# A change to a kernel

A Trainium2 kernel in raw Bass. Each change is traced through the code before it is run; then its result is given, and at the end why.

## The inputs

From the reference program:

~~~python
D_MODEL = 2048
BATCH = 1
SEQ = 512
DEPTH = 1
DEC_BATCH = 8
DEC_SEQ = 1
PAST_LEN = 2048
PAGE_SIZE = 128
N_HEADS = 16
N_KV_HEADS = 2
HEAD_DIM = 64
GROUP = N_HEADS // N_KV_HEADS
ATTN_WIDTH = N_HEADS * HEAD_DIM
KV_WIDTH = N_KV_HEADS * HEAD_DIM
WINDOW = 128
BLOCK = WINDOW
ROPE_THETA = 10000.0
CONV_WIDTH = D_MODEL // 2
CONV_K = 3
D_FF = 5632
PLE_DIM = 256
RMS_EPS = 1e-6
IN_COLS = ATTN_WIDTH + 2 * KV_WIDTH + 3 * CONV_WIDTH + 2 * D_MODEL
kernel_name = "hybrid_swa_sink_shortconv_convffn_step"
_drawn_inputs = setup_inputs
def setup_inputs(seed: int = 0) -> dict:
    key = jax.random.key(seed)
    ks = jax.random.split(key, 26)
    f32 = jnp.float32
    def nrm(k, shape, scale=1.0):
        return jax.random.normal(k, shape, f32) * scale
    def gain(k):
        return 1.0 + 0.05 * jax.random.normal(k, (DEPTH, D_MODEL), f32)
    return {
        "x_prompt": nrm(ks[0], (BATCH, SEQ, D_MODEL)),
        "x_sample": nrm(ks[1], (DEC_BATCH, DEC_SEQ, D_MODEL)),
        "state_attn_k": nrm(ks[2], (DEPTH, DEC_BATCH, WINDOW, N_KV_HEADS, HEAD_DIM)),
        "state_attn_v": nrm(ks[3], (DEPTH, DEC_BATCH, WINDOW, N_KV_HEADS, HEAD_DIM)),
        "state_conv": nrm(ks[4], (DEPTH, DEC_BATCH, CONV_K - 1, CONV_WIDTH)),
        "state_ffn_conv": nrm(ks[5], (DEPTH, DEC_BATCH, CONV_K - 1, D_FF)),
        "p_prompt": nrm(ks[6], (DEPTH, BATCH, SEQ, PLE_DIM)),
        "p_sample": nrm(ks[7], (DEPTH, DEC_BATCH, DEC_SEQ, PLE_DIM)),
        "norm_mix_pre": gain(ks[8]),
        "norm_mix_post": gain(ks[9]),
        "norm_ffn_pre": gain(ks[10]),
        "norm_ffn_post": gain(ks[11]),
        "w_in": nrm(ks[12], (DEPTH, D_MODEL, IN_COLS), D_MODEL ** -0.5),
        "attn_sinks": nrm(ks[13], (DEPTH, N_HEADS), 0.5),
        "conv_w": nrm(ks[14], (DEPTH, CONV_K, CONV_WIDTH), CONV_K ** -0.5),
        "w_attn_branch": nrm(ks[15], (DEPTH, ATTN_WIDTH, D_MODEL), ATTN_WIDTH ** -0.5),
        "w_conv_branch": nrm(ks[16], (DEPTH, CONV_WIDTH, D_MODEL), CONV_WIDTH ** -0.5),
        "b_gate": nrm(ks[17], (DEPTH, 2, D_MODEL), 0.02),
        "w_o": nrm(ks[18], (DEPTH, D_MODEL, D_MODEL), D_MODEL ** -0.5),
        "w_ffn_up": nrm(ks[19], (DEPTH, D_MODEL, 2 * D_FF), D_MODEL ** -0.5),
        "ffn_conv_w": nrm(ks[20], (DEPTH, CONV_K, D_FF), CONV_K ** -0.5),
        "ffn_conv_b": nrm(ks[21], (DEPTH, D_FF), 0.02),
        "w_ffn_down": nrm(ks[22], (DEPTH, D_FF, D_MODEL), D_FF ** -0.5),
        "w_ple": nrm(ks[23], (DEPTH, PLE_DIM, D_MODEL), PLE_DIM ** -0.5),
        "w_ple_gate": nrm(ks[24], (DEPTH, D_MODEL, D_MODEL), D_MODEL ** -0.5),
    }
def setup_inputs(seed=0):
    import zlib
    import numpy as np
    out = dict(_drawn_inputs(seed))
    spreads = {}
    factors = {'attn_sinks': 8.0, 'b_gate': 8.0, 'ffn_conv_b': 5.062}
    for name, (base, spread) in spreads.items():
        noise = np.random.default_rng([zlib.crc32(name.encode()), seed]).standard_normal(out[name].shape)
        drawn = base * np.exp(spread * noise) if base else spread * noise
        out[name] = __import__('jax').numpy.asarray(drawn.astype(out[name].dtype))
    for name, factor in factors.items():
        out[name] = (out[name] * factor).astype(out[name].dtype)
    return out
~~~

## The kernel

This version passes the check below. Parts that the changes do not touch are left out, as marked.

~~~python
from contextlib import ExitStack
import concourse.bass as bass
from concourse import mybir
import numpy as np
P = 128
D = 2048
KD = D // P
TP, TS = 512, 8
T = TP + TS
HALF = T // 2
HD, NH, NKV, GRP = 64, 16, 2, 8
KA = NH * HD // P
# ... lines 13 to 18 left out
EPS = 1e-6
# ... lines 20 to 54 left out
C_MIXPRE, C_MIXPOST, C_FFNPRE, C_FFNPOST = 0, KD, 2 * KD, 3 * KD
C_CONVW = 4 * KD
C_BGATE = C_CONVW + 3 * KA
C_FCONVW = C_BGATE + 2 * KD
C_FCONVB = C_FCONVW + 3 * KF
NCHAN = C_FCONVB + KF
def build(nc, sstream, x_in, p_in, chan_in, sinkp_in, sinks_in, cstate_in, fstate_in,
# ... lines 62 to 65 left out
    with ExitStack() as ctx:
# ... lines 67 to 72 left out
        def at(name, shape, offset, dt=f32):
# ... lines 74 to 82 left out
        def sub(name, shape, dt=f32):
            t_ = at(name, shape, o[0], dt)
            o[0] += -(-int(np.prod(shape[1:])) // 8) * 32
            return t_
# ... lines 87 to 138 left out
        SR = 3 * 32 + GRP
# ... lines 140 to 159 left out
        y_sb = at("y_sb", [P, KD, T], r_g)
# ... lines 161 to 163 left out
        ge = sub("ge", [P, T])
# ... lines 165 to 178 left out
        nv_s = at("nv_s", [P, T], r_c)
# ... lines 180 to 186 left out
        chan = sub("chan", [P, NCHAN])
        ones = sub("ones", [P, P])
        rstd = sub("rstd", [P, T])
        sq_acc = at("sq_acc", [P, 2, HALF], o[0] - XB)
        fs_s = sub("fs_s", [P, KF, TS])
        ctail = sub("ctail", [P, KA, TS + 2])
# ... lines 193 to 198 stand in the diff
        q_scr = scratch("q_scr", [P, KA, T])
        a_scr = scratch("a_scr", [P, KA, T])
        b_scr = scratch("b_scr", [P, KA, T])
        g_scr = scratch("g_scr", [KD, P, 2, T])
        x_scr = scratch("x_scr", [P, KD, T])
        x2_scr = scratch("x2_scr", [P, KD, T])
        ple_scr = scratch("ple_scr", [P, KD, T])
        f_scr = scratch("f_scr", [7, P, KF // 2, HALF])
        pair = [ctx.enter_context(nc.psum_tensor(f"pair{i}", [P, 2, 512], f32)) for i in range(4)]
        bank = [pair[2][:, 0, :], pair[2][:, 1, :], pair[3][:, 0, :], pair[3][:, 1, :]]
        def both(i):
            return pair[i][:, :, 0:HALF]
        def two(ap):
            return ap.rearrange("p (h t) -> p h t", h=2)
# ... lines 213 to 222 left out
        def earlier(u, s=None):
# ... lines 224 to 244 left out
        PLE_S = len(SPLIT)
# ... lines 246 to 269 left out
        def x_tile(k):
            return raw4[:, 0:2, k, :] if k < KH else raw4[:, 2:4, k - KH, :]
# ... lines 272 to 276 left out
            return s if s < 3 else s - 3
        def f_tile(t):
            c = min(t // 16, 2)
            upper, k = divmod(t - 16 * c, DOWN_NK[c])
            return bool(upper), k, 8 * c + k
        def uppers(t):
# ... lines 283 to 288 stand in the diff
        def raw_of(s, j):
            if s == S_GATE and j in (0, 3, 5):
                k0, half = {0: (0, 0), 3: (KH, 0), 5: (KH, 1)}[j]
                return y_sb[:, k0:k0 + KH, half * HALF:(half + 1) * HALF]
            return slot_raw[HOLDS[s][j]]
        def b12_of(s):
            return y_sb[:, 0:KH, HALF:T] if s == S_GATE else slot_raw["12"]
# ... lines 296 to 303 left out
        def sem(name):
            return ctx.enter_context(nc.semaphore(name))
# ... lines 306 to 318 left out
        sum_ready = sem("sum_ready")
        xsq_summed = sem("xsq_summed")
        inv_ready = sem("inv_ready")
        rstd_ready = sem("rstd_ready")
        dve_step = sem("dve_step")
        pool_set = sem("pool_set")
# ... lines 325 to 395 left out
        u_late = sem("u_late")
        h2_rdy = sem("h2_rdy")
# ... lines 398 to 422 left out
        def _(sp):
# ... lines 424 to 442 left out
            def kv_piece(q, a, b, done):
                c = slice(a % KH * P, (a % KH + b - a) * P)
                sp.dma_start(s_raw[0][q][:, c], sstream[0, q, :, c]).then_inc(done, 16)
# ... lines 446 to 549 left out
            def x_store(c):
                sp.wait_ge(xn_rdy, 4 * c + 4)
                sp.dma_start(x_scr[:, 4 * c:4 * c + 4, :], y_sb[:, 4 * c:4 * c + 4, :])\
# ... lines 553 to 624 left out
            for c in range(4):
                sp.wait_ge(xn_rdy, KD + 4 * c + 4)
                sp.dma_start(x2_scr[:, 4 * c:4 * c + 4, :], y_sb[:, 4 * c:4 * c + 4, :])\
# ... lines 628 to 644 left out
        def _(pe):
            def quarter_of(k):
                return s_raw[0][k // KH], s_raw[0][2 + k // KH], slice(k % KH * P, (k % KH + 1) * P)
            def x_half(k, h):
                return raw4[:, 2 * (k // KH) + h, k % KH, :]
            def square_sum():
                pe.wait_ge(sq_added, KD - 1)
                for h in range(2):
                    mm = pe.matmul(pair[1][:, h, 0:HALF], ones[:, :],
                                   sqacc1[:, h * HALF:(h + 1) * HALF], start=True, stop=True)
                mm.then_inc(sum_ready, 1)
            pe.wait_ge(pool_set, 1)
            for n in range(9):
                pe.matmul(pair[0][:, 0, 0:P], ones[:, :], ones[:, :], start=True, stop=True)
            for k in range(KD):
# ... lines 660 to 662 left out
                for n, w in enumerate(quarter_of(k)[:2]):
# ... lines 664 to 667 left out
                    for h in range(2):
                        mm = pe.matmul(pair[2 + n][:, h, 0:HALF], w[:, quarter_of(k)[2]], x_half(k, h),
                                       start=k == 0, stop=k == KD - 1, skip_group_check=True)
                mm.then_inc(kv_used, 1)
            def rotate(r):
# ... lines 673 to 682 left out
                for h in range(2):
                    mm = pe.matmul(pair[2][:, h, 0:HALF], rotm[:, :],
                                   src[:, h * HALF:(h + 1) * HALF], start=True, stop=True)
                mm.then_inc(rope_rot, 1)
# ... lines 687 to 691 left out
            def sample_scores():
# ... lines 693 to 696 left out
                for g in range(NKV):
                    for n in range(TS):
                        r = 32 * (2 * g + n % 2)
                        mm = pe.matmul(bank[2 * g][r:r + GRP, (n // 2) * P:(n // 2 + 1) * P],
                                       q_s[HD * g:HD * g + HD, :, n],
                                       k_cache[HD * g:HD * g + HD, n, :], start=True, stop=True)
                    mm.then_inc(ss_ready, 1)
            def sample_turn():
                pe.wait_ge(ss_prob, 1)
                for n in range(TS // 2):
                    mm = pe.transpose(bank[1][:, n * SR:(n + 1) * SR], ss_sb[:, n, :],
                                      ident[0:SR, 0:SR])
                mm.then_inc(ss_turned, 1)
            def sample_values():
                pe.wait_ge(ss_copied, 1)
                for g in range(NKV):
                    for n in range(TS):
                        r = 32 * (2 * g + n % 2)
                        mm = pe.matmul(bank[0][HD * g:HD * g + HD, n * TS:(n + 1) * TS],
                                       v_cache[:, n, HD * g:HD * g + HD], pTs_sb[:, n // 2, r:r + GRP],
                                       start=True, stop=True)
                mm.then_inc(ss_out, 1)
            def scores(n):
# ... lines 720 to 725 left out
                for g in range(NKV):
                    for v in range(2):
                        mm = pe.matmul(bank[g][:, v * 256:(v + 1) * 256],
# ... lines 729 to 731 left out
                    mm.then_inc(sc_ready, 1)
            def turn(n):
# ... lines 734 to 736 left out
                for g in range(NKV):
                    for j in range(2):
                        for v in range(2):
                            mm = pe.transpose(bank[2 + g][:, j * 256 + v * P:j * 256 + (v + 1) * P],
                                              s_sb[:, 2 * g + v, j * P:(j + 1) * P], ident[:, :])
                    mm.then_inc(pT_ready, 1)
            def values(n):
                blk = n // 4
                pe.wait_ge(pT_out, 2 * n + 2)
                for g in range(NKV):
                    for j in range(2):
                        mm = pe.matmul(bank[2][HD * g:HD * g + HD, 0:256],
                                       v_tok[:, blk + j, HD * g:HD * g + HD],
                                       pT_sb[:, 2 * g + j, :], start=(j == 0), stop=(j == 1))
                mm.then_inc(pv_ready, 1)
            def between(u):
# ... lines 753 to 762 left out
                if u in TURN or u in ATT:
                    here[-1] = lambda: (turn(TURN[u]) if u in TURN else None,
# ... lines 765 to 767 left out
                if u == LAST:
                    here[4] = lambda: turn(ATT[u])
# ... lines 770 to 772 left out
            def bank_of(j, parity):
                a, b = banks[(parity, 3, parity, 2, parity, 3, parity)[j]]
                return pair[a][:, b, 0:HALF]
# ... lines 776 to 793 left out
            def x_sum(n):
                if n == 0:
                    pe.wait_ge(inv_ready, 2)
                pe.wait_ge(sq_ready, KD + n + 1)
                for h in range(2):
                    mm = pe.matmul(pair[2][:, h, 0:HALF], ones[:, :],
                                   sq_x[n % 7][:, h * HALF:(h + 1) * HALF],
                                   start=n == 0, stop=False, skip_group_check=True)
                mm.then_inc(xsq_summed, 1)
            def rest_of_sum():
                pe.wait_ge(sq_added, KD - 1 + KD - 7)
                for h in range(2):
                    mm = pe.matmul(pair[2][:, h, 0:HALF], ones[:, :],
# ... lines 807 to 812 stand in the diff
                if u:
                    for e in (c11_out, c12_out, c22_out, c21_out):
                        pe.wait_ge(e, u)
                for k in range(nk * 2):
                    pe.wait_ge((h_rdy, None, u_rdy, None, None, None, xn_rdy)[s],
                               (KD if s == S_GATE else 0) + (min(k + 1, KD - 2) if s == 2 else k + 1))
                    if s == 2 and k >= KD - 2:
                        pe.wait_ge(u_late, k - KD + 3)
                    for n, outs in enumerate((((0, 1), (1, 1)), ((0, 0), (1, 0)))):
                        q = 2 * n + k // KH
                        if k % KH == 0:
                            pe.wait_ge(s_rdy[r % 2][q], 16 * (r // 2 + 1))
                        for h in range(2):
                            src = (y_sb[:, k, h * HALF:(h + 1) * HALF] if s == S_GATE
                                   else x_half(k, h))
                            a, b = outs[h]
                            mm = pe.matmul(pair[a][:, b, 0:HALF],
                                           s_raw[r % 2][q][:, k % KH * P:(k % KH + 1) * P], src,
                                           start=k == 0, stop=k == nk * 2 - 1, skip_group_check=True)
                    if k >= 2:
                        mm.then_inc(v_used, 1)
                    if k in also:
                        also[k]()
            def raw_product(s, u, j, parity):
# ... lines 837 to 842 left out
                for h in range(2):
# ... lines 844 to 856 left out
                    for kk in range(kh):
                        k = h * kh + kk
                        if s == 1 and is_first(u) and j in (0, 3, 5):
                            pe.wait_ge(merged_ready, (k if j == 0 else KH + k) + 1)
                        mm = pe.matmul(out, w[:, kk * P:kk * P + P], src[:, k, :],
                                       start=j in (0, 1, 3) and k == 0, stop=k == nk - 1,
                                       skip_group_check=True)
# ... lines 864 to 870 stand in the diff
                for j in range(7):
                    if in_fp32(u, j):
                        raw_product(s, u, j, parity)
                    else:
                        split_product(s, u, j, parity, lambda h: (s_of(u, j, h) + 1, s_of(u, j, h) % 4))
            def second_unit(s):
                mixed_unit(s, SETS[s][0] + 1, 1)
            def split_product(s, u, j, parity, weights):
# ... lines 879 to 883 left out
                for h in range(2):
# ... lines 885 to 887 left out
                    for kk in range(kh):
                        k = h * kh + kk
                        for n, (wt, r) in enumerate(((v_hi, hi), (v_hi, lo), (v_lo, hi))):
                            mm = pe.matmul(out, wt[:, slot, kk * P:kk * P + P], r[:, k, :],
# ... lines 892 to 894 left out
                    mm.then_inc(v_used, 1)
# ... lines 896 to 913 left out
            def half_sum(count):
                pe.wait_ge(sq_h_added, count)
                for h in range(2):
                    mm = pe.matmul(pair[2][:, h, 0:HALF], ones[:, :], sq_acc[:, h, :],
                                   start=True, stop=True)
                mm.then_inc(sum_ready, 1)
            def ple_tile(t):
# ... lines 921 to 933 left out
                for kk in range(KP):
                    w = slice((2 * (t % 2) + kk) * P, (2 * (t % 2) + kk + 1) * P)
                    for n, (wt, r) in enumerate(((v_hi, p_hi), (v_hi, p_lo), (v_lo, p_hi))):
                        for h in range(2):
                            mm = pe.matmul(pair[acc][:, h, 0:HALF], wt[:, (PLE_S + i) % 4, w],
                                           r[:, kk, h * HALF:(h + 1) * HALF],
                                           start=kk == 0 and n == 0, stop=kk == KP - 1 and n == 2)
                mm.then_inc(v_used if t % 2 else ple_done, 1)
# ... lines 942 to 945 left out
            def branch_step(m, p, n):
# ... lines 947 to 954 left out
                for h in range(2):
                    pe.wait_ge(v_lo_rdy, 2 * m + (BR_S + h + 1))
                    slot = (BR_S + 2 * p + h) % 4
                    for kk in range(4):
# ... lines 959 to 961 left out
                        for i, (wt, r) in enumerate(((v_hi, br_hi(n, k)), (v_hi, br_lo[n][:, k, :]),
                                                     (v_lo, br_hi(n, k)))):
                            for half in range(2):
                                mm = pe.matmul(pair[2 + p][:, half, 0:HALF],
# ... lines 966 to 968 left out
                    mm.then_inc(v_used, 1)
# ... lines 970 to 981 left out
            for t in range(2, KD):
                ple_tile(t)
                if t >= 10:
                    x_sum(t - 10)
            pe.wait_ge(ple_free, KD)
            for s in range(2, S_GATE + 1):
# ... lines 988 to 994 stand in the diff
        def _(act):
            def warm(func, n):
# ... lines 997 to 1002 stand in the diff
            act.wait_ge(pool_set, 1)
            nc.scalar.activation(table_out[:, 6:7], ones[:, 0:1], ACT.Square)
            act.wait_ge(chan_ready, 16)
            for i, (a, b) in enumerate(X_PARTS):
                act.wait_ge(x_part[i], 16 if i < 2 or b % KH == 0 else 48)
                for k in range(a, b):
                    nc.scalar.activation(x_tile(k), two(x_raw[:, k, :]), ACT.Copy,
                                         scale=chan[:, C_MIXPRE + k:C_MIXPRE + k + 1]).then_inc(x_rdy, 1)
# ... lines 1011 to 1014 left out
            warm(ACT.Sqrt, 0)
            root(0)
            bias = chan[:, C_BGATE:C_BGATE + 2 * KD]
            nc.scalar.activation(bias, bias, ACT.Copy, scale=0.5).then_inc(bias_half, 1)
            warm(ACT.Exp, 1)
            def v_high(n):
# ... lines 1021 to 1033 left out
                nc.scalar.activation(v_hi[:, n % 4, 0:width], src, ACT.Copy,
                                     scale=0.5 if u == "br" else 1.0).then_inc(v_hi_rdy, 1)
            def o_high(s, j):
# ... lines 1037 to 1045 left out
                if s == 2 and j in (5, 6):
                    act.wait_ge(sum_ready, 3)
                if s == S_GATE and j == 6:
                    act.wait_ge(y_stored[0], 32)
                for h in range(2):
# ... lines 1051 to 1055 left out
                    else:
                        act.wait_ge((h_rdy, merged_ready, h2_rdy, None, None, None, xn_rdy)[s],
# ... lines 1058 to 1060 left out
            def copied(u, j, dst, done):
                act.wait_ge(v_used, h_of(u, j, 1) + 1)
                a, b = ((0, u % 2), (1, 1), (0, u % 2))[j]
                nc.scalar.activation(dst, pair[a][:, b, 0:HALF], ACT.Copy).then_inc(done, 1)
# ... lines 1065 to 1095 left out
            def plain_unit(s, d11, d12, d22, d21):
                u = SETS[s][0]
                early = 1 if s == 2 else 5
                for j in range(early):
                    o_high(s, j)
                act.wait_ge(v_used, h_of(u, 6, 1) + 1)
                for dst, (a, b), done in ((d11, (0, 1), c11_out), (d12, (1, 1), c12_out),
                                          (d22, (1, 0), c22_out), (d21, (0, 0), c21_out)):
                    if dst is not None:
                        nc.scalar.activation(dst, pair[a][:, b, 0:HALF], ACT.Copy).then_inc(done, 1)
                for j in range(early, 2 if s == 2 else 5):
                    o_high(s, j)
# ... lines 1108 to 1132 left out
            def by(s, evac, first=None, last=14):
                u0, n, _ = SETS[s]
                if early_split(s):
                    early_unit(s, first or evac)
                    unit(u0 + 1, evac, 18)
                else:
                    if u0 not in PLAIN:
                        first_unit(s, first or evac)
# ... lines 1141 to 1145 left out
            def y_square(u, m):
# ... lines 1147 to 1152 left out
                nc.scalar.activation(sq_h[:, (n if u < U_UP else n + 1) % 2, :],
                                     y_sb[:, 2 * i + t, half * HALF:(half + 1) * HALF],
                                     ACT.Square).then_inc(sq_h_rdy, 1)
            def y_evac(squares, copies):
                def evac(u, i):
# ... lines 1158 to 1160 left out
                    if copies and i == (0 if is_first(u) else 1):
                        copied(u, 0, y_sb[:, 2 * n, 0:HALF], r1_out)
                    if copies and i == 3:
                        copied(u, 1, y_sb[:, 2 * n + 1, HALF:T], r5_out)
                    if copies and i == 5:
                        copied(u, 2, y_sb[:, 2 * n, HALF:T], r2_out)
# ... lines 1167 to 1184 left out
            def sigmoid_g(u, n):
# ... lines 1186 to 1189 left out
                nc.scalar.activation(d_h[u % 2][:, n, :], d_h[u % 2][:, n, :], ACT.Tanh, scale=0.5,
                                     bias=chan[:, C_BGATE + KD * n + i:C_BGATE + KD * n + i + 1])\
# ... lines 1192 to 1215 left out
            def conv_first(m):
                for n in range(2):
# ... lines 1218 to 1221 left out
                    nc.scalar.activation(cv[n][:, 0:TP], d_h[(U_CONV + 3 * m + 1) % 2][:, n, 0:TP],
                                         ACT.Copy, scale=chan[:, c:c + 1]).then_inc(cv_tap, 1)
            def sample_scaled():
                act.wait_ge(ss_ready, 2)
                act.wait_ge(pool_set, 4)
                for r in (64, 96):
                    nc.scalar.activation(ss_sb[r:r + GRP, :, :],
                                         bank[2][r:r + GRP, :].rearrange("p (n s) -> p n s", n=TS // 2),
                                         ACT.Copy, scale=SCALE).then_inc(ss_scaled, 1)
# ... lines 1231 to 1271 left out
            plain_unit(0, d[:, 0, 0:HALF], d[:, 0, HALF:T], d[:, 1, HALF:T], d[:, 1, 0:HALF])
# ... lines 1273 to 1287 left out
            warm(ACT.Sqrt, 2)
# ... lines 1289 to 1297 left out
            def ple_evac(t):
# ... lines 1299 to 1304 left out
                nc.scalar.activation(two(ple_sb[:, t, :]), both((3, 1, 0)[t % 3]), ACT.Copy)\
                  .then_inc(ple_free, 1)
            def square_x(n):
# ... lines 1308 to 1314 left out
                nc.scalar.activation(sq_x[n % 7][:, :], y_sb[:, n, :], ACT.Square)\
                  .then_inc(sq_ready, 1)
            def raw_row(n):
                nc.scalar.activation(x_tile(n), two(y_sb[:, n, :]), ACT.Copy,
                                     scale=chan[:, C_FFNPRE + n:C_FFNPRE + n + 1]).then_inc(u_rdy, 1)
# ... lines 1320 to 1336 left out
            def gelu(t):
# ... lines 1338 to 1340 left out
                nc.scalar.activation(ge[:, :], fcv[:, :], ACT.Gelu_apprx_tanh,
                                     bias=chan[:, C_FCONVB + t:C_FCONVB + t + 1])\
                  .then_inc(gelu_ready, 1)
            def tap(t):
# ... lines 1345 to 1347 left out
                if t == 0:
                    act.wait_ge(u_late, 3)
                nc.scalar.activation(fcv[:, 0:TP], fzb[t % 2][:, 0:TP], ACT.Copy,
                                     scale=chan[:, C_FCONVW + t:C_FCONVW + t + 1]).then_inc(conv_tap, 1)
# ... lines 1352 to 1371 left out
            plain_unit(2, fzb[0][:, 2:2 + HALF], fzb[0][:, 2 + HALF:2 + T], g_half[0][:, :], None)
# ... lines 1373 to 1380 left out
            warm(ACT.Sqrt, 4)
# ... lines 1382 to 1418 left out
            plain_unit(S_GATE, d[:, 0, 0:HALF], d[:, 0, HALF:T], d[:, 1, HALF:T], d[:, 1, 0:HALF])
# ... lines 1420 to 1423 left out
        def _(dve):
            class Steps:
                k = 0
                def done(self, ins):
                    ins.then_inc(dve_step, 1)
                    self.k += 1
                def wait(self):
                    dve.wait_ge(dve_step, self.k)
            st = Steps()
            def invert(n):
                dst = nv_a if n == 0 else nv_s
                dve.wait_ge(sum_ready, n + 1)
                if n:
                    dve.wait_ge(rstd_ready, n)
                st.done(dve.tensor_scalar(two(dst[:, :]), both(2 if n else 1), 1.0 / D, EPS,
# ... lines 1439 to 1444 stand in the diff
                    ins = dve.tensor_tensor(sqacc1[:, :], sq_a[0][:, :], sq_a[1][:, :], ALU.add)
                else:
                    dve.wait_ge(sq_added, k - 1)
                    ins = dve.tensor_tensor(sqacc1[:, :], sqacc1[:, :], sq_a[k % 2][:, :], ALU.add)
                ins.then_inc(sq_added, 1)
            invert(0)
            def h_row(k):
                dve.wait_ge(kv_used, k + 1)
                dve.tensor_tensor(x_tile(k), x_tile(k), two(rstd[:, :]), ALU.mult).then_inc(h_rdy, 1)
            def states():
                dve.wait_ge(tab_ready, 16 * 8)
                for nb, wcol, state, dst in ((KA, C_CONVW, cst_sb, cs_s), (KF, C_FCONVW, fst_sb, fs_s)):
                    if nb == KF:
                        dve.wait_ge(state_done, 1)
                    for j, o_ in ((0, dst), (1, cst_tmp)):
                        st.done(dve.tensor_tensor(
                            o_[:, 0:nb, :], state[:, :, :, j],
                            chan[:, wcol + nb * j:wcol + nb * (j + 1)].unsqueeze(2)
                            .to_broadcast([P, nb, TS]), ALU.mult))
                    st.wait()
                    dve.tensor_tensor(dst[:, 0:nb, :], dst[:, 0:nb, :], cst_tmp[:, 0:nb, :],
                                      ALU.add).then_inc(state_done, 1)
            def kv_evac(n):
                dve.wait_ge(kv_used, KD)
                dve.tensor_tensor(two((k_in, vT_sb)[n][:, :]), both(2 + n), two(rstd[:, :]), ALU.mult)\
                   .then_inc(kv_out, 1)
            def sine(r):
# ... lines 1472 to 1476 left out
                dve.tensor_tensor(two(rope_s[:, :]), both(2), two(sin[:, :]), ALU.mult)\
                   .then_inc(rope_sin, 1)
            def cosine(r):
                src = d_h[(U_Q + r // 2) % 2][:, r % 2, :] if r < KA else k_in[:, :]
                dve.wait_ge(rope_rot, r + 1)
                dve.tensor_tensor(src, src, cos[:, :], ALU.mult).then_inc(rope_cos, 1)
            def turn_q(r):
# ... lines 1484 to 1487 left out
                dve.tensor_tensor(dst, src, rope_s[:, :], ALU.add).then_inc(rope_done, 1)
# ... lines 1489 to 1500 left out
            def per_row(col):
                return sm[:, col, :].unsqueeze(2).to_broadcast([SR, TS // 2, BLK])
            def sample_max():
                dve.wait_ge(ss_ready, 1)
                dve.wait_ge(pool_set, 4)
                for r in (0, 32):
                    st.done(dve.tensor_scalar(ss_sb[r:r + GRP, :, :],
                                              bank[0][r:r + GRP, :].rearrange("p (n s) -> p n s", n=TS // 2),
                                              SCALE, None, ALU.mult))
                st.wait()
                dve.wait_ge(ss_scaled, 2)
                st.done(dve.tensor_reduce(sm[:, 0, :], ss_sb[:, :, :], AX.X, ALU.max))
                st.wait()
                st.done(dve.tensor_scalar(sm[:, 0, :], sm[:, 0, :], sinks[0:SR, :], None, ALU.max))
                st.wait()
                dve.tensor_scalar(sm[:, 1, :], sm[:, 0, :], -1.0, sinks[0:SR, :], ALU.mult, ALU.add)\
# ... lines 1517 to 1519 left out
            def sample_prob():
                dve.wait_ge(ss_exp, 2)
                st.done(dve.tensor_reduce(sm[:, 3, :], ss_sb[:, :, :], AX.X, ALU.add))
                st.wait()
                st.done(dve.tensor_tensor(sm[:, 3, :], sm[:, 3, :], sm[:, 2, :], ALU.add))
                st.wait()
                st.done(dve.reciprocal(sm[:, 4, :], sm[:, 3, :]))
                st.wait()
                dve.tensor_tensor(ss_sb[:, :, :], ss_sb[:, :, :], per_row(4), ALU.mult)\
# ... lines 1529 to 1539 left out
            def masked(n, g):
# ... lines 1541 to 1545 left out
                for v in range(2):
                    h = 2 * g + v
                    ins = dve.tensor_tensor_reduce(
                        s_sb[:, h, :], bank[g][:, v * 256:(v + 1) * 256], mask_blk[:, :],
                        SCALE, -3.0e38, ALU.add, ALU.max, small[:, 0, h:h + 1])
                st.done(ins)
            def shifts(n):
                st.wait()
                w = n % 4
                sk = sinkp[:, 4 * w:4 * w + 4]
                st.done(dve.tensor_tensor(small[:, 0, 0:4], small[:, 0, 0:4], sk, ALU.max))
                st.wait()
                st.done(dve.tensor_scalar(small[:, 1, 0:4], small[:, 0, 0:4], -1.0, None, ALU.mult))
                st.wait()
                dve.tensor_tensor(small[:, 2, 0:4], sk, small[:, 0, 0:4], ALU.subtract)\
                   .then_inc(m_ready, 1)
            def probabilities(n):
                dve.wait_ge(e_ready, n + 1)
                st.done(dve.tensor_tensor(small[:, 3, 0:4], small[:, 3, 0:4], small[:, 4, 0:4],
                                          ALU.add))
                st.wait()
                st.done(dve.reciprocal(small[:, 5, 0:4], small[:, 3, 0:4]))
                st.wait()
                dve.tensor_tensor(s_sb[:, :, :], s_sb[:, :, :],
                                  small[:, 5, 0:4].unsqueeze(2).to_broadcast([P, 4, 2 * BLK]),
                                  ALU.mult).then_inc(prob_ready, 1)
            def z_of(m):
                return d_h[(U_CONV + 3 * m + 1) % 2]
            def conv_z(m, n):
# ... lines 1575 to 1578 left out
                dve.tensor_tensor(z, z, d_h[(u + 1) % 2][:, n, :], ALU.mult).then_inc(z_rdy, 1)
            def conv_w(tap, j):
                return chan[:, C_CONVW + KA * tap + j:C_CONVW + KA * tap + j + 1]
            def conv_tap1(m, n):
# ... lines 1583 to 1586 left out
                st.done(dve.scalar_tensor_tensor(out=c[:, 1:TP], in0=z[:, 0:TP - 1], scalar=conv_w(1, j),
                                                 in1=c[:, 1:TP], op0=ALU.mult, op1=ALU.add))
                st.done(dve.scalar_tensor_tensor(out=c[:, TP:T], in0=z[:, TP:T], scalar=conv_w(2, j),
                                                 in1=cs_s[:, j, :], op0=ALU.mult, op1=ALU.add))
                dve.tensor_copy(ctail[:, j, :], z[:, TP - 2:T])
            def conv_tap0(m, n):
                j = 2 * m + n
                z, c = z_of(m)[:, n, :], cv[n]
                st.wait()
                dve.scalar_tensor_tensor(out=c[:, 2:TP], in0=z[:, 0:TP - 2], scalar=conv_w(0, j),
                                         in1=c[:, 2:TP], op0=ALU.mult, op1=ALU.add).then_inc(cv_rdy, 1)
            def conv_b(m, n):
# ... lines 1599 to 1603 left out
                dve.tensor_tensor(d, d, cv[n][:, :], ALU.mult).then_inc(b_rdy, 1)
# ... lines 1605 to 1608 left out
            def v_low(n):
# ... lines 1610 to 1615 left out
                if SPLIT[n][0] == "br":
                    ins = dve.scalar_tensor_tensor(out=v_lo[:, n % 4, 0:width], in0=src, scalar=0.5,
                                                   in1=high, op0=ALU.mult, op1=ALU.subtract)
                else:
                    ins = dve.tensor_tensor(v_lo[:, n % 4, 0:width], src, high, ALU.subtract)
# ... lines 1621 to 1627 left out
            def s1(u, h):
# ... lines 1629 to 1639 left out
                dve.tensor_tensor(w_src(u, 1, h), quarter(u, 2, h), quarter(u, 3, h), ALU.add)\
# ... lines 1641 to 1706 left out
            def x_bank(u):
                return pair[0][:, u % 2, 0:HALF]
            y_bank, z_bank = pair[1][:, 0, 0:HALF], pair[1][:, 1, 0:HALF]
            def first_unit(s, evac):
# ... lines 1711 to 1721 left out
                both_halves(s4, u)
                both_halves(t4, s)
                both_halves(s1, u + 1)
                both_halves(s3, u + 1)
                evac(u, 9)
                evac(u, 11)
# ... lines 1728 to 1734 stand in the diff
                if s == 1:
                    t2(s, 1)
                    t3(s, 1)
                evac(u, 0)
                evac(u, 1)
                both_halves(s2, u)
# ... lines 1741 to 1759 left out
            def plain_unit(s):
                u = SETS[s][0]
                if s == 2:
                    for k in range(KH):
                        h2_row(k)
                    dve.wait_ge(h2_rdy, KH)
                    both_halves(t1, s)
                both_halves(s1, u + 1)
                both_halves(s3, u + 1)
                if s == 2:
                    for k in range(KH, KD):
                        h2_row(k)
                    dve.wait_ge(h2_rdy, KD)
                else:
                    both_halves(t1, s)
                both_halves(t2, s)
                if s != 2:
                    both_halves(t3, s)
                    both_halves(t4, s)
                if s == S_GATE:
                    o_low(s, 0)
# ... lines 1781 to 1809 left out
            def unit(u, evac, last):
# ... lines 1811 to 1813 left out
                first = (1, 3, 5, 9) if adds else (9,)
                for i in range(14):
                    if i in first:
# ... lines 1817 to 1835 left out
                    if i not in first:
                        evac(u, i)
            def by(s, evac, first=None):
                u0, n, _ = SETS[s]
                if early_split(s):
                    early_unit(s, first or evac)
                    unit(u0 + 1, evac, False)
                else:
                    if u0 in PLAIN:
                        plain_unit(s)
                    else:
                        first_unit(s, first or evac)
# ... lines 1848 to 1850 left out
            def sums(u, i, d11, d12, d22):
                if i == 7:
                    produced(u, 3)
                    dve.wait_ge(r1_out, u + 1 - earlier(u))
                    dve.tensor_tensor(d11, y_bank, d11, ALU.add).then_inc(c11_out, 1)
                if i == 9:
                    produced(u, 4)
                    dve.wait_ge(r5_out, u + 1 - earlier(u))
                    dve.tensor_tensor(d22, x_bank(u), d22, ALU.add).then_inc(c22_out, 1)
                if i == 11:
                    produced(u, 5)
                    dve.wait_ge(r2_out, u + 1 - earlier(u))
                    dve.tensor_tensor(d12, z_bank, d12, ALU.add).then_inc(c12_out, 1)
            def sq_count(u, m):
                return 4 * (u - U_O) + m if u < U_UP else 4 * N_O + 4 * (u - U_DOWN - 16) + m
            def add_square(u, m):
# ... lines 1867 to 1870 left out
                dve.tensor_tensor(sq_acc[:, half, :], sq_acc[:, half, :], sq_h[:, n % 2, :], ALU.add)\
                   .then_inc(sq_h_added, 1)
            def y_evac(adds, squares=False):
                def evac(u, i):
                    n = (u - U_O) if u < U_UP else (u - U_DOWN) % 8
                    ta, tb = y_sb[:, 2 * n, :], y_sb[:, 2 * n + 1, :]
                    d11, d12, d21, d22 = ta[:, 0:HALF], ta[:, HALF:T], tb[:, 0:HALF], tb[:, HALF:T]
                    if adds and i == 1:
                        produced(u, 0)
                        dve.tensor_tensor(d11, x_bank(u), d11, ALU.add).then_inc(r1_out, 1)
                    if adds and i == (2 if is_first(u) else 3):
                        produced(u, 1)
                        dve.tensor_tensor(d22, z_bank, d22, ALU.add).then_inc(r5_out, 1)
                    if adds and i == 5:
                        produced(u, 2)
                        dve.tensor_tensor(d12, x_bank(u), d12, ALU.add).then_inc(r2_out, 1)
# ... lines 1887 to 1896 left out
                    if i == 13:
                        produced(u, 6)
                        if adds:
                            dve.tensor_tensor(d21, x_bank(u), d21, ALU.add).then_inc(c21_out, 1)
# ... lines 1901 to 1979 left out
            dve.wait_ge(rstd_ready, 1)
# ... lines 1981 to 1984 left out
            def branch(m):
# ... lines 1986 to 1988 left out
                row, g = x_tile(t), two(g_in[m % 2][:, :])
                if m < KD:
                    if m == 0:
                        dve.wait_ge(v_used, h_of(U_O - 1, 6, 1) + 1)
                    dve.scalar_tensor_tensor(out=row, in0=g, scalar=1.0, in1=both(2 + m % 2),
                                             op0=ALU.add, op1=ALU.mult).then_inc(br_free, 1)
                else:
                    if m > KD:
                        dve.wait_ge(merged_ready, t)
                    dve.scalar_tensor_tensor(out=two(ma_sb[:, :]), in0=g, scalar=1.0, in1=both(2 + m % 2),
                                             op0=ALU.add, op1=ALU.mult).then_inc(br_free, 1)
                    dve.wait_ge(br_free, m + 1)
                    dve.tensor_tensor(row, row, two(ma_sb[:, :]), ALU.add).then_inc(merged_ready, 1)
# ... lines 2002 to 2021 left out
            def wo_evac(u, i):
                y_evac(False, True)(u, i)
                if u == U_UP - 1 and i == 9:
                    p_low()
            by(1, wo_evac)
            add_square(U_UP - 1, 2)
# ... lines 2028 to 2035 stand in the diff
                    dve.tensor_tensor(two(y_sb[:, k, :]), two(y_sb[:, k, :]), x_tile(k), ALU.add)\
                       .then_inc(xn_rdy, 1)
                for t in range(4):
                    dve.wait_ge(op_in[t], 64 * turn + 16)
                product(0)
                for k in range(1, KD):
                    product(k)
                    add(k - 1)
                    if k in after:
                        after[k]()
                add(KD - 1)
            v_low(PLE_S + 4)
            invert(1)
            v_low(PLE_S + 5)
            dve.wait_ge(rstd_ready, 2)
            new_x(C_MIXPOST, 0, {3: lambda: v_low(PLE_S + 6), 7: lambda: v_low(PLE_S + 7)})
            def late_row(n):
                dve.wait_ge(xn_rdy, n + 1)
                dve.tensor_scalar(x_tile(n), two(y_sb[:, n, :]), chan[:, C_FFNPRE + n:C_FFNPRE + n + 1],
                                  None, ALU.mult).then_inc(u_late, 1)
            def square_add(n):
                dve.wait_ge(sq_ready, KD + n + 1)
                if n > 7:
                    dve.wait_ge(sq_added, KD - 1 + n - 7)
                dve.tensor_tensor(sq_sum[:, :], sq_x[6][:, :] if n == 7 else sq_sum[:, :], sq_x[n % 7][:, :],
                                  ALU.add).then_inc(sq_added, 1)
            late_row(KD - 2)
# ... lines 2063 to 2070 stand in the diff
                    c = C_FCONVW + n * KF + t
                    return chan[:, c:c + 1]
                if step == 0:
                    if t == 0:
                        dve.wait_ge(u_late, 3)
                    dve.wait_ge(c11_out, U_UP + t + 1)
                    dve.wait_ge(c12_out, U_UP + t + 1)
                    if t:
                        dve.wait_ge(gelu_ready, t)
                    dve.scalar_tensor_tensor(out=fcv[:, TP:T], in0=z[:, TP + 2:T + 2], scalar=w(2),
                                             in1=fs_s[:, t, :], op0=ALU.mult, op1=ALU.add)\
                       .then_inc(conv_step, 1)
                    dve.tensor_copy(ftail[:, t, :], z[:, TP:T + 2])
                if step == 1:
                    dve.wait_ge(conv_tap, t + 1)
                    dve.scalar_tensor_tensor(out=fcv[:, 0:TP], in0=z[:, 1:TP + 1], scalar=w(1),
                                             in1=fcv[:, 0:TP], op0=ALU.mult, op1=ALU.add)\
                       .then_inc(conv_step, 1)
                if step == 2:
                    dve.wait_ge(conv_step, 2 * t + 2)
                    dve.scalar_tensor_tensor(out=fcv[:, 0:TP], in0=z[:, 2:TP + 2], scalar=w(2),
                                             in1=fcv[:, 0:TP], op0=ALU.mult, op1=ALU.add)\
                       .then_inc(fconv_ready, 1)
            def f_out(t):
                u = U_UP + t
# ... lines 2096 to 2102 stand in the diff
                    for c in (0, 1):
                        dve.wait_ge(x_stored[c], 16)
                elif uppers(t):
                    dve.wait_ge(up_stored, 48 * uppers(t))
                dst = fo if upper else f_low[:, k, :, :]
                dve.tensor_tensor(dst[:, 0, :], ge[:, 0:HALF], x_bank(u), ALU.mult)\
                   .then_inc(c21_out, 1)
                dve.wait_ge(c22_out, u + 1)
                dve.tensor_tensor(dst[:, 1, :], ge[:, HALF:T], g_half[t % 2][:, :], ALU.mult)\
# ... lines 2112 to 2131 left out
                    dve.tensor_tensor(b11, f_diff[:, 0, :], b11, ALU.subtract).then_inc(forms_rdy, 1)
            def up_evac(u, i):
                t = u - U_UP
                z = fzb[u % 2]
                late = 7 if t == 1 else 0
                if t == 1 and i == 5:
# ... lines 2138 to 2144 stand in the diff
                    f_out(t - 1)
# ... lines 2146 to 2152 stand in the diff
                    conv(KF - 1, i)
                if u == U_DOWN and i == 5:
                    form(KF - 1, 1)
                    f_out(KF - 1)
                    for j in (2, 6, 4):
                        form(KF - 1, j)
                y_evac(False)(u, i)
            by(3, first_down)
            by(4, y_evac(True))
# ... lines 2162 to 2169 stand in the diff
                return d_first if u == U_GATE else d_sb[u % 2]
            def gate_mul(u, n):
                i = u - U_GATE
                d, pl = d_of(u), pl_sb[u % 2] if i else pl_first
                dve.wait_ge(sig_ready, 2 * i + n + 1)
                dve.wait_ge(pl_in[i % 2], 16 * (i // 2 + 1))
                dve.tensor_tensor(d[:, n, :], d[:, n, :], pl[:, n, :], ALU.mult).then_inc(gated, 1)
            def gate_add(u, n):
# ... lines 2178 to 2181 left out
                xx = xx_sb[u % 2][:, n, :] if i else y_sb[:, n, :]
                dve.wait_ge(gated, 2 * i + n + 1)
                dve.tensor_tensor(d[:, n, :], d[:, n, :], xx, ALU.add).then_inc(x_out, 1)
# ... lines 2185 to 2201 left out
        def _(pool):
            pool.memset(ones[:, :], 1.0).then_inc(pool_set, 1)
            pool.memset(kT_sb[:, 0:BLK], 0.0).then_inc(pool_set, 1)
            pool.memset(v_tok[:, 0, :], 0.0).then_inc(pool_set, 1)
# ... lines 2206 to 2217 left out
            pool.memset(ss_sb[:, :, :], 0.0).then_inc(pool_set, 1)
# ... lines 2219 to 2243 left out
            def add_first_sum(u):
# ... lines 2245 to 2251 left out
                    pool.wait_ge(v_lo_rdy, s_of(w, 1, 1) + 1)
                pool.wait_ge(s2_done, 2 * (w - earlier(w)) + 2)
                if u > U_O + 1:
                    pool.wait_ge(s1_dma, 32 * summed(u - 1))
                pool.dma_start(s_one[:, 0:n], sstream[r_of(u), 2, :, 0:n]).then_inc(s1_dma, 16)
                pool.wait_ge(s1_dma, 32 * summed(u) - 16)
# ... lines 2258 to 2263 stand in the diff
                pool.wait_ge(x_stored[c], 16)
            for z in fzb:
                pool.memset(z[:, 0:2], 0.0).then_inc(pool_set, 1)
            add_first_sum(U_UP + 1)
            add_first_sum(U_UP + 2)
            pool.wait_ge(f_ready, 1)
# ... lines 2270 to 2272 left out
def kernel(**inputs):
# ... lines 2274 to 2283 left out
    def quads(w1, w2, k1, k2):
        nk, nt = len(k1), w1.shape[1] // P
        out = np.zeros((nt, 4, P, KH * P), f)
        for n, (w, k) in enumerate(((w1, k1), (w1, k2), (w2, k1), (w2, k2))):
            rows = np.concatenate([w[P * b:P * b + P] for b in k])
            out[:, n, :, :nk * P] = (rows.reshape(nk, P, nt, P).transpose(2, 1, 0, 3)
# ... lines 2290 to 2301 left out
    gates = quads(w_in[:, g0:g0 + D], w_in[:, g0 + D:g0 + 2 * D], lower, upper)
# ... lines 2303 to 2318 left out
    chan = np.concatenate([cols(v["norm_mix_pre"]), cols(v["norm_mix_post"]),
# ... lines 2320 to 2346 left out
    feeds = dict(
        sstream=sstream, x=x, p=p, chan=chan, sinkp=sinkp, sinks=sinks,
# ... lines 2349 to 2370 left out
    y = g["y"].reshape(D, T).T
# ... lines 2372 to 2382 left out
~~~

## The check

Each version is built for the chip and then run in the instruction-level simulator with its race detector on. The run must end, and the outputs must be finite and agree with the reference within bounds. A version can fail by a data race, a semaphore race, a deadlock, NaN or inf, wrong values, a read of memory that it has not written, or a refusal by the build. The simulator fills memory that was never written with NaN and refuses most reads of bytes that still belong to an earlier tile. The race detector takes semaphore waits and drains, with what follows from them, as order. Queue order serves between TensorE's matmuls and transposes, except in the row-tile case below; on another engine it does not order a compute instruction's write after an earlier compute instruction's read, whatever the distance. It also counts as data races, when nothing orders them, two engines on one PSUM bank and 32-partition quadrant, reads included; two matmuls from different row tiles of one tiling mode into one bank and quadrant; and two Pool instructions in which different Q7 cores both read or both write the same 16 partitions, the cores being counted from each operand's start partition. A wait on an engine's compute instruction covers its earlier compute instructions. Most reads of SBUF or PSUM bytes last written under another tensor's name are refused, padding included.

## Change 1, to the kernel above

~~~diff
--- before.py
+++ after.py
@@ -193,6 +193,7 @@
         ftail = sub("ftail", [P, KF, TS + 2])
         small = sub("small", [P, 6, 8])
         table_out = sub("table_out", [P, 8])
+        in_group = sub("in_group", [P, 4])
         assert o[0] <= nc.sbuf_usable_end, (o[0], nc.sbuf_usable_end)
         def scratch(name, shape):
             return nc.dram_tensor(name, shape, f32, kind="Internal").ap()
@@ -283,6 +284,9 @@
             return sum(f_tile(w)[0] for w in range(t))
         def lowers(t):
             return t - uppers(t)
+        QT = T // 4
+        def group_of(n, g):
+            return pair[n][:, g // 2, g % 2 * QT:g % 2 * QT + QT]
         def halves(s, h):
             kh = SETS[s][2] // 2
             return slice(h * kh, (h + 1) * kh)
@@ -807,6 +811,13 @@
                                    sq_sum[:, h * HALF:(h + 1) * HALF],
                                    start=False, stop=True, skip_group_check=True)
                 mm.then_inc(sum_ready, 1)
+            def spread(n):
+                pe.wait_ge(pool_set, 9)
+                pe.wait_ge(rstd_ready, n + 1)
+                for g in range(4):
+                    mm = pe.matmul(group_of(3, g), in_group[:, g:g + 1].to_broadcast([P, P]), rstd[:, 0:QT],
+                                   start=True, stop=True)
+                mm.then_inc(sum_ready, 1)
             def plain_unit(s, also={}):
                 u, _, nk = SETS[s]
                 r = r_of(u)
@@ -864,7 +875,7 @@
                     mm.then_inc(v_used, 1)
             def first_unit(s):
                 if SETS[s][0] in PLAIN:
-                    plain_unit(s, {7: rest_of_sum} if s == 2 else {})
+                    plain_unit(s, {7: rest_of_sum, 11: lambda: spread(2)} if s == 2 else {})
                     return
                 mixed_unit(s, SETS[s][0], 0)
             def mixed_unit(s, u, parity):
@@ -988,7 +999,9 @@
                 if s == S_GATE:
                     half_sum(2 + 4 * N_O + 4 * 8)
                     for n in range(14):
-                        pe.matmul(pair[3][:, n % 2, 0:HALF], ones[:, :], chan[:, 0:HALF],
+                        if n == 6:
+                            spread(3)
+                        pe.matmul(pair[0][:, n % 2, 0:HALF], ones[:, :], chan[:, 0:HALF],
                                   start=True, stop=True)
                 units(s)
         @block.scalar
@@ -997,6 +1010,10 @@
                 nc.scalar.activation(table_out[:, n:n + 1], chan[:, 0:1], func)
             def root(n):
                 act.wait_ge(inv_ready, n + 1)
+                if n >= 2:
+                    nc.scalar.activation(rstd[:, 0:QT], nv_s[:, 0:QT], ACT.Sqrt, scale=1.0 / 1024)\
+                      .then_inc(rstd_ready, 1)
+                    return
                 src = nv_a if n == 0 else nv_s
                 nc.scalar.activation(rstd[:, :], src[:, :], ACT.Sqrt).then_inc(rstd_ready, 1)
             act.dma_start(chan[:, :], chan_in).then_inc(chan_ready, 16)
@@ -1439,6 +1456,15 @@
                                           ALU.mult, ALU.add))
                 st.wait()
                 dve.reciprocal(dst[:, :], dst[:, :]).then_inc(inv_ready, 1)
+            def invert_grouped(n):
+                dve.wait_ge(sum_ready, 2 * n - 1)
+                dve.wait_ge(rstd_ready, n)
+                for g in range(4):
+                    rows = slice(32 * g, 32 * g + 32)
+                    st.done(dve.tensor_scalar(nv_s[rows, 0:QT], group_of(2, g)[rows, :], 1.0 / D, EPS,
+                                              ALU.mult, ALU.add))
+                st.wait()
+                dve.reciprocal(nv_s[:, 0:QT], nv_s[:, 0:QT]).then_inc(inv_ready, 1)
             for k in range(1, KD):
                 dve.wait_ge(sq_ready, k + 1)
                 if k == 1:
@@ -1728,7 +1754,7 @@
                 evac(u, 13)
             def h2_row(k):
                 rows_done(U_UP, k)
-                dve.tensor_tensor(x_tile(k), x_tile(k), two(rstd[:, :]), ALU.mult).then_inc(h2_rdy, 1)
+                dve.tensor_tensor(x_tile(k), x_tile(k), both(3), ALU.mult).then_inc(h2_rdy, 1)
             def early_unit(s, evac):
                 u = SETS[s][0]
                 nxt = s_of(u + 1, 0)
@@ -2028,8 +2054,9 @@
             add_square(U_UP - 1, 3)
             def new_x(gain, turn, after={}):
                 def product(k):
-                    dve.scalar_tensor_tensor(out=y_sb[:, k, :], in0=y_sb[:, k, :],
-                                             scalar=chan[:, gain + k:gain + k + 1], in1=rstd[:, :],
+                    dve.scalar_tensor_tensor(out=two(y_sb[:, k, :]), in0=two(y_sb[:, k, :]),
+                                             scalar=chan[:, gain + k:gain + k + 1],
+                                             in1=both(3) if turn else two(rstd[:, :]),
                                              op0=ALU.mult, op1=ALU.mult).then_inc(xu_rdy, 1)
                 def add(k):
                     dve.wait_ge(xu_rdy, KD * turn + k + 1)
@@ -2063,8 +2090,8 @@
             late_row(KD - 1)
             for n in range(7, KD):
                 square_add(n)
-            invert(2)
-            dve.wait_ge(rstd_ready, 3)
+            invert_grouped(2)
+            dve.wait_ge(sum_ready, 4)
             def conv(t, step):
                 z = fzb[t % 2]
                 def w(n):
@@ -2096,7 +2123,7 @@
                 produced(u, 6)
                 dve.wait_ge(gelu_ready, t + 1)
                 if t == 0:
-                    st.done(dve.tensor_tensor(ge[:, :], ge[:, :], rstd[:, :], ALU.mult))
+                    st.done(dve.tensor_tensor(two(ge[:, :]), two(ge[:, :]), both(3), ALU.mult))
                     st.wait()
                 upper, k, _ = f_tile(t)
                 if t == 0:
@@ -2138,7 +2165,7 @@
                     first = fzb[0][:, 2:2 + T]
                     dve.wait_ge(c11_out, U_UP + 1)
                     dve.wait_ge(c12_out, U_UP + 1)
-                    dve.tensor_tensor(first, first, rstd[:, :], ALU.mult).then_inc(u_late, 1)
+                    dve.tensor_tensor(two(first), two(first), both(3), ALU.mult).then_inc(u_late, 1)
                 if t and late <= i <= late + 2:
                     conv(t - 1, i - late)
                 if t and i == (11 if t == 1 else 6):
@@ -2146,7 +2173,7 @@
                 if t and i in (5, 7, 8, 9):
                     form(t - 1, {5: 1, 7: 2, 8: 6, 9: 4}[i])
                 sums(u, i, z[:, 2:2 + HALF], z[:, 2 + HALF:2 + T], g_half[u % 2][:, :])
-            dve.wait_ge(pool_set, 6)
+            dve.wait_ge(pool_set, 11)
             by(2, up_evac)
             def first_down(u, i):
                 if u == U_DOWN and i <= 2:
@@ -2162,8 +2189,8 @@
             by(5, y_evac(True, True))
             add_square(U_GATE - 1, 2)
             add_square(U_GATE - 1, 3)
-            invert(3)
-            dve.wait_ge(rstd_ready, 4)
+            invert_grouped(3)
+            dve.wait_ge(sum_ready, 6)
             new_x(C_FFNPOST, 1)
             dve.wait_ge(xn_rdy, 2 * KD)
             def d_of(u):
@@ -2258,6 +2285,11 @@
                 pool.dma_start(s_one[:, 0:n], sstream[r_of(u), 3, :, 0:n], accum_op=ALU.add).then_inc(s1_dma, 16)
             for u in range(U_O + 1, U_UP):
                 add_first_sum(u)
+            pool.memset(in_group[:, :], 0.0).then_inc(pool_set, 1)
+            pool.wait_ge(pool_set, 5)
+            for g in range(4):
+                pool.memset(in_group[32 * g:32 * g + 32, g:g + 1], 1.0).then_inc(pool_set, 1)
+            pool.wait_ge(pool_set, 9)
             pool.wait_ge(u_rdy, KD - 2)
             pool.wait_ge(u_late, 2)
             for c in (2, 3):
~~~

### Trace

1. Hunks in order.
- `in_group`, a `sub` of [P, 4], adds 32 bytes.
- `QT = T // 4` = 130. `group_of(n, g)` is a 130-column slice of `pair[n]`, bank `g // 2`, column 0 or 130.
- PE `spread(n)`: four matmuls into `pair[3]`, waits on `pool_set` 9 and `rstd_ready` n+1, one `sum_ready` increment.
- `plain_unit(2)` runs `spread(2)` at k = 11.
- The gate warm-up moves from `pair[3]` to `pair[0]`, with `spread(3)` at n = 6.
- `root(n >= 2)` writes only `rstd[:, 0:QT]`, with scale 1/1024.
- `invert_grouped` reads `pair[2]` and writes `nv_s[:, 0:QT]`.
- `h2_row`, `new_x` turn 1, `f_out(0)` and the t = 1 rescale of `fzb[0]` read `both(3)` instead of `rstd`.
- DVE waits become `sum_ready` 4 and 6, and `pool_set` 11.
- Pool gains five memsets and two waits.

2. Arithmetic. T = 520, HALF = 260. Groups 0 and 1 are columns 0:130 and 130:260 of the first bank; groups 2 and 3 are the same columns of the second. Together they are exactly `both(n)`. The sum in `pair[2]` comes from a `ones` matmul, so every partition holds every token's sum. Rows 32g to 32g+31 of `nv_s` therefore take group g. After the reciprocal, `root` gives sqrt(inv/1024) = rstd/32. In `spread`, the stationary operand is column g of `in_group` repeated 128 times, so output (m, t) is the sum over 32 rows of rstd/32, which is rstd for group g on all partitions. For g = 3 the output is `pair[3][:, 1, 130:260]`, tokens 390 to 519. The values are right.

3. Operands. Does any new instruction break a rule? `h2_row`, `product`, and the `ge` and `first` multiplies each have one PSUM tensor input, the other being SBUF; the Trainium skill's PSUM page permits at most one. `two(first)` splits the 520 columns from offset 2, shape [P, 2, 260], matching `both(3)`. The four `tensor_scalar` calls start input and output at the same partition 32g. The moving operand has 130 columns, and each output stays inside one bank. The stationary step of 0 is an element step along the partition, and dim 0 still steps one row. Legal.

4. Accumulation bits. Group 1's `start=True` clears the bits of the whole bank, not the data, as the Trainium skill's PSUM page states. Every spread matmul is a complete group, so group 0's values stay. The groups open at k = 11 are in `pair[0]` and `pair[1]`, so they are untouched.

5. `pool_set`. `ones`, `kT_sb`, `v_tok` and `ss_sb` make 4, agreeing with the wait of 4 for `ss_sb` and the old final 6 after the two `fzb` memsets. Now `in_group` gives 5, the four row memsets 9, the `fzb` memsets 11. PE waits 9, DVE 11. The full memset and the row memsets use different Q7 cores on the same partitions; `pool.wait_ge(pool_set, 5)` separates them. The row memsets touch disjoint partitions. Could `tap` on ACT read `fzb[:, 0:2]` too early? `tap(0)` waits `u_late` 3, which DVE raises after its wait for 11. Closed.

6. `sum_ready`. The order on PE is `square_sum` 1, O `half_sum` 2, `rest_of_sum` 3, `spread(2)` 4, gate `half_sum` 5, `spread(3)` 6. `invert_grouped(2)` waits 3 and `invert_grouped(3)` waits 5. The DVE waits of 4 and 6 match the spreads. ACT's printed wait of 3 keeps its meaning. All increments come from PE in program order, so no wait is ambiguous. Waits in omitted lines cannot be judged.

7. Deadlock at k = 11? `rest_of_sum` ran at k = 7, and its `sq_added` count comes from DVE `square_add`, printed before `invert_grouped(2)`. DVE then needs `rstd_ready` 2, already reached by root(1), and raises `inv_ready` 3. ACT's root(2) raises `rstd_ready` 3; PE continues and DVE gets 4. The call site of root(2) is omitted. If it came after ACT's `plain_unit(2)`, which waits for `v_used` of the whole unit, PE would stall. The kernel before the change needed `rstd_ready` 3 on DVE before `h2_row`, and `o_high` for s = 2 names `h2_rdy` as its source, which places root(2) ahead. An omitted wait just before root(2) on a `v_used` value above that of k = 11 cannot be excluded, though nothing printed suggests one. Pool reaches its new memsets after the O-unit sums, before `u_rdy`, so 9 does not depend on this unit.

8. The gate. PE's `half_sum` gives 5, DVE inverts, ACT root(3) gives `rstd_ready` 4, and PE's spread at n = 6 gives 6. Before the change, DVE needed root(3) before `new_x`, and PE's gate unit waits on `xn_rdy`, so root(3) precedes that unit's completion. The cycle is open.

9. `pair[3]` lifetime. The last earlier readers are the `branch` reads and ACT's `ple_evac`; PE passed `pe.wait_ge(ple_free, KD)` first. During up and down, products use `pair[0]` and `pair[1]`, as do `x_bank`, `y_bank` and `z_bank`, so `both(3)` survives to `f_out(0)`. `spread(3)` rewrites it after `rstd_ready` 4, which follows all those DVE reads. In the gate, warm-ups 6 to 13 would have overwritten it, but they now use `pair[0]`.

10. Does the warm-up on `pair[0]` race with the last down unit? Previously, `plain_unit`'s `c11_out` to `c21_out` waits preceded any write there. Now only `half_sum(2 + 4 * N_O + 4 * 8)` does. That count includes `add_square(U_GATE - 1, 3)`, which DVE issues after `by(5, ...)`, so all DVE reads of `x_bank` are earlier. ACT's copies from `pair[0]` precede its squares, whose `sq_h_rdy` DVE awaits. Both readers are ordered before PE. Closed.

11. `rstd` and `nv_s` reuse. Root(2) overwrites `rstd` after `inv_ready` 3, raised by DVE after its turn 0 `product` calls. Root(3) overwrites what `spread(2)` read: `sum_ready` 4 goes to DVE, which raises `inv_ready` 4. `nv_s` is rewritten only after `rstd_ready` n, and its 130 columns are written on all four row groups before the reciprocal, with `st.wait()` between. Every printed later reader of the full `rstd` was converted.

12. Weighing. No fault appears in the printed lines. The riskiest new access is the warm-up write into `pair[0]`, closed by the full `sq_h_added` count in `half_sum`. What remains open is the omitted position of root(2) and any omitted `sum_ready` wait. The forecast is a pass.

Verdict before the run: it passes the check (chance of passing: 83 in 100).

### Result

The version passed the check.

## Why change 1 passed

A near version failed with a data race:

~~~text
RaceCondition: Serialization hazard (Pool instruction with Q7 core 0 writing SBUF partitions 32-47 then Pool instruction with Q7 core 2 writing SBUF partitions 32-47): the earlier instruction is Pool instruction #66 and engine Pool is only synchronized with Pool instructions through #64 when the current instruction issues; two Q7 cores both reading, or both writing, the same 16 SBUF partitions at the same time can corrupt data and hang the Pool engine (seen on trn2 hardware). Make the Pool engine wait for the earlier instruction's completion before it issues the current one.
Earlier instruction:
[cut]
~~~

From that version to this one:

~~~diff
--- before.py
+++ after.py
@@ -2290,4 +2290,5 @@
             for g in range(4):
                 pool.memset(in_group[32 * g:32 * g + 32, g:g + 1], 1.0).then_inc(pool_set, 1)
+            pool.wait_ge(pool_set, 9)
             pool.wait_ge(u_rdy, KD - 2)
             pool.wait_ge(u_late, 2)
~~~

The version holds most narrowly on Pool. `pool.memset(in_group[32 * g:32 * g + 32, g:g + 1], 1.0)` starts at partition 32g, while the later `pool.memset(z[:, 0:2], 0.0)` starts at 0. With cores counted from the operand's start partition, partitions 32-47 belong to core 0 in the g = 1 memset and to core 2 in the `fzb` memset. The different tensors do not matter: the rule in the message concerns two cores both writing the same 16 partitions.

`pool.wait_ge(pool_set, 9)` keeps this right. One full memset brings the count to 5 and the four row memsets to 9, so Pool goes on only when all four have completed. The near version lacks exactly that line. Its message, core 0 then core 2 on partitions 32-47, likely names the g = 1 memset as #66 and the first `fzb` memset as the later one. "Synchronized ... through #64" fits `pool.wait_ge(pool_set, 5)` covering the full memset. The waits left there, such as `pool.wait_ge(u_rdy, KD - 2)`, did not order those row memsets.

The row memsets need no wait among themselves, since their partitions are disjoint. The new PSUM use passes too: the gate warm-up moved to `pair[0]`, so `both(3)` is not overwritten.

On a chip. No chip run of this version is shown, and a pass in the simulator leaves that open.

The trace in hindsight. The forecast was right, but its reasons left the narrowest place unexamined. Of Pool's two new waits, step 5 justified only `pool.wait_ge(pool_set, 5)`; it never tested the row memsets against the `fzb` memsets, which Pool's own wait of 9 protects. Step 12 instead ranked the `pair[0]` write as riskiest.

One false step, step 5: "The full memset and the row memsets use different Q7 cores on the same partitions". That holds for g = 1, 2 and 3; at g = 0 both start at partition 0 and use the same cores.

Step 7's placing of root(2), and steps 6, 9 and 10 in part, rested on left-out lines. The pass settles in the simulator the doubts about root(2) and unseen `sum_ready` waits.

To carry over. When Pool memsets with a nonzero start partition are added, map the cores from each operand's start and check the next Pool instructions on the same partitions, even on another tensor, for a wait on completion.
